# A change to a kernel

A Trainium2 kernel in Tile. Each change is traced through the code before it is run; then its result is given, and at the end why.

## The inputs

From the reference program:

~~~python
D_MODEL = 1024
BATCH = 1
SEQ = 1024
DEPTH = 1
MIX_WIDTH = 512
N_BRANCH = 4
MLA_HEADS = 8
QK_NOPE = 64
QK_ROPE = 32
V_HEAD = 64
Q_LORA = 384
KV_LORA = 256
ROPE_THETA = 10000.0
Q_BLOCK = 128
POOL_WINDOWS = (2, 4, 8, 16)
POOL_GROUP = MIX_WIDTH // 4
SSD_HEADS = 8
SSD_HEADDIM = 64
SSD_GROUPS = 2
SSD_STATE = 64
SSD_CHUNK = 128
CONV_WIDTH = 4
SSD_XBC = SSD_HEADS * SSD_HEADDIM + 2 * SSD_GROUPS * SSD_STATE
LRU_BLOCKS = 8
LRU_BLOCK = MIX_WIDTH // LRU_BLOCKS
LRU_C = 8.0
D_FF = 4 * D_MODEL
PLE_DIM = 256
EPS = 1e-6
SPLIT_SIZES = (Q_LORA, KV_LORA, QK_ROPE,
               MIX_WIDTH,
               MIX_WIDTH, SSD_XBC, SSD_HEADS,
               MIX_WIDTH, MIX_WIDTH,
               N_BRANCH * D_MODEL)
IN_COLS = sum(SPLIT_SIZES)
GRID_W = 64
CTX_LEN = 256
CHUNK = 64
GLA_HEADS = 4
GLA_DK = 64
GLA_DV = 128
GLA_GATE_RANK = 16
GLA_GATE_TAU = 16.0
RET_HEADS = 4
RET_DK = 128
RET_DV = 128
RET_GAMMA_EXP0 = 5
ROPE_BASE = 10000.0
N_EXPERTS = 16
EXPERT_FF = 1408
def setup_inputs(seed=0):
    out = dict(first_inputs(seed))
    for name, value in second_inputs(seed + 1).items():
        if name != "x":
            out[name + "_2"] = value
    return out
def setup_inputs(seed=0):
    import zlib
    import numpy as np
    out = dict(_drawn_inputs(seed))
    spreads = {}
    factors = {'q_norm': 8.0,
     'kv_norm': 8.0,
     'ssd_conv_b': 7.222,
     'lru_conv_b': 3.253,
     'lru_b_a': 64.0,
     'lru_b_i': 64.0,
     'g_ple': 7.845,
     'norm1_w_2': 4.745,
     'gla_gate_b_2': 5.283,
     'gla_norm_w_2': 8.0,
     'ret_norm_w_2': 8.0,
     'norm2_w_2': 6.914}
    for name, (base, spread) in spreads.items():
        noise = np.random.default_rng([zlib.crc32(name.encode()), seed]).standard_normal(out[name].shape)
        drawn = base * np.exp(spread * noise) if base else spread * noise
        out[name] = jnp.asarray(drawn.astype(out[name].dtype))
    for name, factor in factors.items():
        out[name] = (out[name] * factor).astype(out[name].dtype)
    return out
~~~

## The kernel

This version passes the check below. Parts that the changes do not touch are left out, as marked.

~~~python
import math
from contextlib import ExitStack
import numpy as np
import concourse.bass as bass
import concourse.tile as tile
from concourse import mybir
from concourse.bass import ds, ts
from concourse.masks import make_identity
F32 = mybir.dt.float32
F32R = mybir.dt.float32r
BF16 = mybir.dt.bfloat16
I32 = mybir.dt.int32
# ... lines 13 to 21 left out
D = 1024
# ... lines 23 to 27 left out
def emit(tc, I, out, dbg=None):
# ... lines 29 to 32 left out
    const = top.enter_context(tc.tile_pool(name="const", bufs=1))
    dram = top.enter_context(tc.tile_pool(name="dram", bufs=1, space=DRAM))
    bank = {}
    pstack = ExitStack()
    def psum_layout(mm, ax):
        pstack.close()
        bank.update(pool=pstack.enter_context(tc.tile_pool(name="psum", bufs=1, space=PSUM)), mm=mm, ax=ax)
# ... lines 40 to 73 left out
    def split(hi, lo, src, scale=None):
        S.activation(hi, src, AF.Copy, scale=1.0 if scale is None else scale)
        if scale is None:
            V.tensor_sub(lo, src, hi.bitcast(F32))
        else:
            V.scalar_tensor_tensor(lo, src, scale, hi.bitcast(F32), op0=OP.mult, op1=OP.subtract)
# ... lines 80 to 95 left out
    def norm_tile(x, dst, c, row, pool, bufs=2, add=None):
# ... lines 97 to 104 left out
    def bcast_row(pool, src, n, name, bufs=None):
# ... lines 106 to 116 left out
        with tc.tile_pool(name="parp", bufs=1) as pp:
# ... lines 118 to 150 left out
    hh = hs_.enter_context(tc.tile_pool(name="hh", bufs=2))
    wst = ExitStack()
    wp = wst.enter_context(tc.tile_pool(name="wst", bufs=2))
# ... lines 154 to 160 left out
    def fetch_segs(srcs, kt, n):
        hi = wp.tile([128, kt, n], F32R, name="w_hi", tag="wh", bufs=2)
        lo = wp.tile([128, kt, n], F32R, name="w_lo", tag="wl", bufs=2)
        kh = (kt + 1) // 2
        for a in range(0, kt, kh):
# ... lines 166 to 171 left out
            split(hi[:, a:b], lo[:, a:b], r[:, :b - a])
        return hi, lo
# ... lines 174 to 194 left out
    with tc.tile_pool(name="xin", bufs=1) as xp:
# ... lines 196 to 204 left out
        with tc.tile_pool(name="lru", bufs=1) as lp:
# ... lines 206 to 252 left out
        with tc.tile_pool(name="pool", bufs=1) as pp:
# ... lines 254 to 287 left out
        with tc.tile_pool(name="krdt", bufs=1) as kp:
# ... lines 289 to 296 left out
        with tc.tile_pool(name="ssd", bufs=1) as sp:
# ... lines 298 to 415 left out
    def mla():
        with tc.tile_pool(name="mla", bufs=1) as mp, ExitStack() as ctx2:
# ... lines 418 to 449 left out
            np_ = nst.enter_context(tc.tile_pool(name="mlan", bufs=1))
# ... lines 451 to 475 left out
            mp2 = ctx2.enter_context(tc.tile_pool(name="mla2", bufs=1))
# ... lines 477 to 481 left out
            for hg in range(4):
# ... lines 483 to 537 left out
                for s, (i, h) in enumerate(steps):
# ... lines 539 to 546 left out
                    for b in range(0, n, 512):
# ... lines 548 to 556 left out
                        pTs.append(pT)
# ... lines 558 to 563 left out
                    if h == 1:
# ... lines 565 to 569 left out
                        if hg == 3 and i == 3:
                            queue.append(merge_ahead0())
# ... lines 572 to 626 left out
    gp = early.enter_context(tc.tile_pool(name="gst", bufs=1))
# ... lines 628 to 659 left out
    queue.append(gates(gp))
    queue.append(merge_ahead())
# ... lines 662 to 665 left out
    ep = early.enter_context(tc.tile_pool(name="early", bufs=1))
# ... lines 667 to 671 left out
    xrp = fst.enter_context(tc.tile_pool(name="xres", bufs=1, side="right"))
    xres = xrp.tile([128, NT, D], F32, name="xres")
    nrm = fst.enter_context(tc.tile_pool(name="nrm", bufs=1, side="right"))
# ... lines 675 to 679 left out
    with tc.tile_pool(name="merge", bufs=1) as mg:
# ... lines 681 to 717 left out
    for n in ("c_2", "c_ctx_2"):
        t = pm_vec(I[n], n)
        S.activation(t, t, AF.Silu)
        cvec.append(t)
    with tc.tile_pool(name="ff", bufs=1) as fp:
        queue.append(ada(fp))
# ... lines 724 to 776 left out
    dump("x2", xres.rearrange("p i d -> p (i d)"))
# ... lines 778 to 790 left out
    with tc.tile_pool(name="ple", bufs=1) as pl:
# ... lines 792 to 866 left out
    wp = wst.enter_context(tc.tile_pool(name="wst2", bufs=1))
# ... lines 868 to 905 left out
    spool = sm.enter_context(tc.tile_pool(name="small2", bufs=1, side="right"))
# ... lines 907 to 929 left out
    def context():
        with tc.tile_pool(name="ctxh", bufs=1) as hp, ExitStack() as inner:
# ... lines 932 to 939 left out
            cp = inner.enter_context(tc.tile_pool(name="ctx", bufs=1))
# ... lines 941 to 1058 left out
        with tc.tile_pool(name="rrope", bufs=1) as ap:
# ... lines 1060 to 1090 left out
        with tc.tile_pool(name="gtmp", bufs=1) as tp:
# ... lines 1092 to 1108 left out
        with tc.tile_pool(name=f"gla{pr}", bufs=1) as g2:
# ... lines 1110 to 1216 left out
    def retention():
        oT = None
        with tc.tile_pool(name="ret", bufs=1) as rp:
# ... lines 1220 to 1280 left out
            def scores(h, x):
                qT, kT, rv = x
                scs = []
                for g in range(2):
# ... lines 1285 to 1291 left out
                    scs.append(sc)
# ... lines 1293 to 1339 left out
    with tc.tile_pool(name="gla", bufs=1) as gp:
# ... lines 1341 to 1386 left out
        pjp = pj.enter_context(tc.tile_pool(name="proj", bufs=1, side="right"))
# ... lines 1388 to 1390 left out
        queue.append(projections(pjp, cosT, sinT))
# ... lines 1392 to 1403 left out
    rt = fin.enter_context(tc.tile_pool(name="route", bufs=1, side="right"))
# ... lines 1405 to 1408 left out
    rq = rst_.enter_context(tc.tile_pool(name="topk", bufs=1, side="right"))
    x1st = ExitStack()
    rp = x1st.enter_context(tc.tile_pool(name="rout", bufs=1, side="right"))
# ... lines 1412 to 1430 left out
    slot = rt.tile([128, 128], BF16, name="t_io")
    G.iota(slot, pattern=[[1, 128]], base=1, channel_multiplier=0, allow_small_or_imprecise_dtypes=True)
# ... lines 1433 to 1442 left out
    with tc.tile_pool(name="wrt", bufs=1) as tp:
# ... lines 1444 to 1484 left out
    for h in range(2):
        x1 = [rp.tile([128, D], F32, name="x1", bufs=5) for _ in range(4)]
        ss = rp.tile([128, 4, 4], F32, name="q_ss", bufs=2)
        for i in range(4):
            SP.dma_start(x1[i], xfd[h * 512 + i * 128:h * 512 + (i + 1) * 128, :])
        rs = rp.tile([128, 4], F32, name="q_rs", bufs=2)
        def rstd(i):
            r = rs[:, i:i + 1]
            V.tensor_reduce(r, ss[:, i], axis=AX.X, op=OP.add)
            rstd_of(r, r, D)
        wait = []
        for c in range(4):
            w = ahead.pop(0) if ahead else wo(c)
            def part(p, i, k0, k1):
                mm3(p, oT[h], w, k1 - k0, lambda t, k: t[:, k0 + k, i * 128:(i + 1) * 128],
                    lambda t, k: t[:, k0 + k, :], start=k0 == 0, stop=k1 == KD)
            ps = [ps_mm()[:, :256] for _ in range(4)] if h == 0 and c == 0 else None
            if ps:
                for i in range(4):
                    part(ps[i], i, 0, KD - 1)
            for i in range(4):
                if ps:
                    p = ps[i]
                    part(p, i, KD - 1, KD)
                else:
                    p = ps_mm()[:, :256]
                    part(p, i, 0, KD)
                t = rp.tile([128, 256], F32, name="o_t", bufs=3)
                V.tensor_mul(t, p, m2[:, c * 256:(c + 1) * 256])
                xr = x1[i][:, c * 256:(c + 1) * 256]
                (V if c == 3 and h else G).tensor_add(xr, xr, t)
                S.activation(t, xr, AF.Square, accum_out=ss[:, i, c:c + 1])
                wait.append(route(h, i, c, xr))
                if len(wait) > 3:
                    next(wait.pop(0))
                if len(wait) > 2:
                    next(wait[0])
                if c == 3:
                    rstd(i)
                    if h == 0 or i < 3:
                        finish(x1[i], rs[:, i:i + 1], h * 4 + i)
        for _ in range(2):
            for q in wait:
                next(q, None)
        if h == 0:
            mod_row(rp, 0, 5, "m5", dst=m5)
        amod, bmod = rt.tile([128, KD], F32, name="t_am"), rt.tile([128, KD], F32, name="t_bm")
        am = rt.tile([128, 3, KD], F32, name="t_mm")
        for t, src, r in ((am[:, 0], I["b_ada_2"], 4), (amod, modd, 4), (am[:, 1], I["norm2_w_2"], 0),
                          (am[:, 2], I["b_ada_2"], 3), (bmod, modd, 3)):
            SP.dma_start(t, raw(src, r * D, [[KD, 128], [1, KD]]))
        V.tensor_add(amod, amod, am[:, 0])
        V.scalar_tensor_tensor(amod, amod, 1.0, am[:, 1], op0=OP.add, op1=OP.mult)
        V.tensor_add(bmod, bmod, am[:, 2])
        l = lg[:, h * 4:h * 4 + 4]
        V.tensor_mul(l, l, rs[:, :, None].to_broadcast([128, 4, 16]))
        V.tensor_add(l, l, lb[:, None, :].to_broadcast([128, 4, 16]))
    af = rq.tile([128, NT, 16], F32, name="q_af")
    sm_ = rq.tile([128, NT], F32, name="q_sm")
    B = lambda t: t[:, :, None].to_broadcast([128, NT, 16])
    V.tensor_reduce(sm_, lg, axis=AX.X, op=OP.max)
    V.tensor_sub(af, lg, B(sm_))
    S.activation(af, af, AF.Exp)
    V.tensor_reduce(sm_, af, axis=AX.X, op=OP.add)
    V.reciprocal(sm_, sm_)
    V.tensor_mul(af, af, B(sm_))
    afr = rq.tile([128, NT, 16, 8], F32, name="q_afr")
    V.tensor_copy(afr, af[:, :, :, None].to_broadcast([128, NT, 16, 8]))
    aR = rq.tile([128, T], F32, name="q_aR")
    for h in range(2):
        p = ps_ax("q_at")
        for i in range(4):
            P.transpose(p[:, i * 128:(i + 1) * 128], afr[:, h * 4 + i].rearrange("p a b -> p (a b)"), ident)
        if h:
            V.tensor_copy(aR[:, H5(h)], p)
        else:
            S.activation(aR[:, H5(h)], p, AF.Copy)
    finish(x1[3], rs[:, 3:4], 7)
    x1st.close()
    wst.close()
    hs_.close()
    psum_layout(6, 2)
# ... lines 1567 to 1587 stand in the diff
        P.matmul(ps, x[0][:, k], w[0][:, c0:c1], start=k == 0, stop=False)
        P.matmul(ps, x[0][:, k], w[1][:, c0:c1], start=False, stop=False)
        P.matmul(ps, x[1][:, k], w[0][:, c0:c1], start=False, stop=k == last)
    tau = rq.tile([128, 1], I32, name="q_tau")
    G.memset(tau, 0)
    junk = rq.tile([128, T], F32, name="q_junk")
    thr = jk[:, 0:1]
    for d in range(10):
        cnt = rq.tile([128, 1], F32, name="q_cnt", bufs=2)
        dg = rq.tile([128, 1], I32, name="q_dg", bufs=2)
        V.tensor_scalar(junk, aR, thr.bitcast(F32), None, op0=OP.is_ge, op1=OP.add, accum_out=cnt)
        if d < 9:
            tj = rq.tile([128, 1], I32, name="q_tj", bufs=2)
            V.tensor_tensor(tj, tau, jk[:, d + 1:d + 2], op=OP.bitwise_or)
        V.tensor_scalar(cnt, cnt, 127.5, None, op0=OP.is_ge)
        p = ps_ax("q_dgp")
        P.matmul(p[:, 0:1], bo.rearrange("p a b -> p (a b)"), cnt, start=True, stop=True)
        V.tensor_scalar(dg, p[:, 0:1], 1.0, float(1 << (27 - 3 * d)), op0=OP.subtract, op1=OP.mult)
        if d < 9:
            thr = rq.tile([128, 1], I32, name="q_thr", bufs=2)
            V.tensor_tensor(thr, tj, dg, op=OP.bitwise_or)
        V.tensor_tensor(tau, tau, dg, op=OP.bitwise_or)
    p = ps_ax("q_tr")
    P.transpose(p[:, 0:128], tau.bitcast(F32).to_broadcast([128, 128]), ident)
    tb = p[:, 0:128:8][:, :, None].to_broadcast([128, 16, NT])
    m = rq.tile([128, 2, 16, NT], BF16, name="q_m")
    av = af.rearrange("p i e -> p e i")
    V.tensor_tensor(m[:, 0], av, tb, op=OP.is_gt)
    V.tensor_tensor(m[:, 1], av, tb, op=OP.is_equal)
    run = rq.tile([128, 2, 16, NT], BF16, name="q_run")
    flat = lambda t: t.rearrange("p e i -> p (e i)")
    for x in range(2):
        V.tensor_tensor_scan(flat(run[:, x]), flat(reset), flat(m[:, x]), 0.0, op0=OP.mult, op1=OP.add)
    all_ = rq.tile([128, 16, NT], BF16, name="q_all")
    V.tensor_copy(all_, run[:, 0, :, NT - 1:NT].to_broadcast([128, 16, NT]))
    p = ps_ax("q_rk")
    p4 = p[:, 0:256].rearrange("p (x e i) -> p x e i", x=2, e=16)
    for x in range(2):
        o = p[:, x * 128:(x + 1) * 128]
        P.matmul(o, onesb, flat(run[:, x]), start=True, stop=False)
        P.matmul(o, tri1, flat(m[:, x]), start=False, stop=x == 0)
        if x:
            P.matmul(o, onesb, flat(all_), start=False, stop=True)
    u = rq.tile([128, 2, 16, NT], F32, name="q_u")
    V.tensor_mul(u, m, p4)
    V.tensor_add(pos, u[:, 0], u[:, 1])
    a3 = rq.tile([128, 2, NT, 16], F32, name="q_a3")
    V.tensor_copy(vals[:, :, :, 2], af)
    V.tensor_sub(a3[:, 0], af, vals[:, :, :, 2])
    V.tensor_copy(vals[:, :, :, 3], a3[:, 0])
    V.tensor_sub(a3[:, 1], a3[:, 0], vals[:, :, :, 3])
    V.tensor_copy(vals[:, :, :, 4], a3[:, 1])
    def hot(e):
        ohs = []
        for b in range(0, NT, 4):
            oh = mq.tile([128, 4, 128], BF16, name="t_oh", bufs=2)
            V.tensor_tensor(oh, slot[:, None, :].to_broadcast([128, 4, 128]),
                            pos[:, e, b:b + 4, None].to_broadcast([128, 4, 128]), op=OP.is_equal)
            ohs.append(oh)
        return ohs
    def choose(e, ohs):
        p = ps_ax("q_ch")
        for i in range(NT):
            P.matmul(p[:, 0:5], ohs[i // 4][:, i % 4], vals[:, i, e], start=i == 0, stop=i == NT - 1)
        V.tensor_scalar(idx[:, e:e + 1], p[:, 0:1], p[:, 1:2], None, op0=OP.add)
        V.tensor_reduce(gat[:, e:e + 1], p[:, 2:5], axis=AX.X, op=OP.add)
    rst_.close()
    mq = moe.enter_context(tc.tile_pool(name="moe2", bufs=1))
    def gather(e):
        xe = mq.tile([128, D], F32, name="e_x", bufs=1)
        G.indirect_dma_start(out=xe, out_offset=None, in_=h2d,
                             in_offset=bass.IndirectOffsetOnAxis(ap=idx[:, e:e + 1], axis=0))
        return xe
    def turn_x(xe):
        x = (mq.tile([128, KD, 128], F32R, name="e_xh", bufs=2), mq.tile([128, KD, 128], F32R, name="e_xl", bufs=2))
        for b in range(2):
            p = ps_ax("e_xt")
            for j in range(4):
                P.transpose(p[:, j * 128:(j + 1) * 128], xe[:, b * 4 + j::8], ident)
            f = lambda t: t[:, b * 4:b * 4 + 4].rearrange("p j t -> p (j t)")
            t = mq.tile([128, 4, 128], F32, name="e_t", bufs=1)
            V.tensor_mul(t, p.rearrange("p (j t) -> p j t", j=4),
                         amod[:, b * 4:b * 4 + 4, None].to_broadcast([128, 4, 128]))
            G.tensor_add(t, t, bmod[:, b * 4:b * 4 + 4, None].to_broadcast([128, 4, 128]))
            split(f(x[0]), f(x[1]), t.rearrange("p j t -> p (j t)"))
        return x
    def wide(e, which, x, act):
        acc = [ps_mm() for _ in CH]
        src = (I["w_exp_gate_2"], I["w_exp_up_2"])[which][0, e].rearrange("(p j) n -> p (j n)", j=KD)
        for a, n, w in pieces(src, KD * 1408, 1408):
            for (c0, c1), p in zip(CH, acc):
                mmk(p[:, :c1 - c0], x, a // 1408, w, c0, c1, KD - 1)
        for (c0, c1), p in zip(CH, acc):
            if which == 0:
                S.activation(act[:, c0:c1], p[:, :c1 - c0], AF.Silu)
            else:
                V.tensor_mul(act[:, c0:c1], act[:, c0:c1], p[:, :c1 - c0])
    def turn_act(act):
        aT = (mq.tile([128, FFT, 128], F32R, name="e_ah", bufs=1), mq.tile([128, FFT, 128], F32R, name="e_al", bufs=1))
        for b in range(0, FFT, 4):
            n = min(4, FFT - b)
            p = ps_ax("e_at")
            for j in range(n):
                P.transpose(p[:, j * 128:(j + 1) * 128], act[:, b + j::FFT], ident)
            f = lambda t: t[:, b:b + n].rearrange("p j t -> p (j t)")
            split(f(aT[0]), f(aT[1]), p[:, :n * 128])
        return aT
    def down(e, aT):
        acc = [ps_mm() for _ in range(2)]
        src = I["w_exp_down_2"][0, e].rearrange("(p j) n -> p (j n)", j=FFT)
        for a, n, w in pieces(src, FFT * D, 1536):
            for c in range(0, n, 512):
                k, half_ = divmod((a + c) // 512, 2)
                mmk(acc[half_], aT, k, w, c, c + 512, FFT - 1)
        ye = mq.tile([128, D], F32, name="e_y", bufs=1)
        for c, p in enumerate(acc):
            V.scalar_tensor_tensor(ye[:, H5(c)], p, gat[:, e:e + 1], m5[:, H5(c)], op0=OP.mult, op1=OP.mult)
        if e == 15:
            return ye
        G.indirect_dma_start(out=xacc, out_offset=bass.IndirectOffsetOnAxis(ap=idx[:, e:e + 1], axis=0),
                             in_=ye, in_offset=None, compute_op=OP.add)
    def slots_tokens(e):
        o = mq.tile([128, KD, 128], F32R, name="e_ot", tag="e_xh", bufs=2)
        for b in range(0, NT, 4):
            oh = mq.tile([128, 4, 128], F32, name="e_oh", tag="e_t", bufs=1)
            V.tensor_tensor(oh, slot[:, None, :].to_broadcast([128, 4, 128]),
                            pos[:, e, b:b + 4, None].to_broadcast([128, 4, 128]), op=OP.is_equal)
            p = ps_ax("e_op")
            for j in range(4):
                P.transpose(p[:, j * 128:(j + 1) * 128], oh[:, j], ident)
            S.activation(o[:, b:b + 4].rearrange("p j t -> p (j t)"), p, AF.Copy)
        return o
# ... lines 1720 to 1726 stand in the diff
        yh = mq.tile([128, D], F32R, name="y_hi", tag="e_xl", bufs=2)
        yl = mq.tile([128, 1408], F32R, name="y_lo", tag="e_ah", bufs=1)[:, :D]
        for c in range(2):
            split(yh[:, H5(c)], yl[:, H5(c)], ye[:, H5(c)])
        jk = mq.tile([128, 1408], F32, name="z_j", tag="e_act", bufs=1)[:, :D]
        for i in range(NT):
            for c in range(2):
                p = ps_mm()
                P.matmul(p, o[:, i], yh[:, H5(c)], start=True, stop=False)
                P.matmul(p, o[:, i], yl[:, H5(c)], start=False, stop=True)
                V.tensor_add(x2[i][:, H5(c)], x2[i][:, H5(c)], p)
            ssq = mq.tile([128, 1], F32, name="z_ssq", bufs=8)
            S.activation(jk, x2[i], AF.Square, accum_out=ssq)
            rstd_of(ssq, ssq, D)
            if i in (1, 3, 5):
                S.activation(x2[i], x2[i], AF.Copy, scale=ssq)
                G.tensor_mul(x2[i], x2[i], fw)
            else:
                V.scalar_tensor_tensor(x2[i], x2[i], ssq, fw, op0=OP.mult, op1=OP.mult)
            SP.dma_start(out[0, i * 128:(i + 1) * 128, :], x2[i])
    def new_act():
        return mq.tile([128, 1408], F32, name="e_act", bufs=1)
    choose(0, hot(0))
    xs = {0: gather(0)}
    choose(1, hot(1))
    xs[1] = gather(1)
    x, act = turn_x(xs[0]), new_act()
    wide(0, 0, x, act)
    choose(2, hot(2))
    nx = turn_x(xs[1])
    wide(0, 1, x, act)
    for e in range(16):
        if e < 14:
            xs[e + 2] = gather(e + 2)
        aT = turn_act(act)
        if e < 13:
            oh = hot(e + 3)
        if e < 15:
            x, act = nx, new_act()
            wide(e + 1, 0, x, act)
        if e < 13:
            choose(e + 3, oh)
        if e < 14:
            nx = turn_x(xs[e + 2])
        if e == 15:
            o = slots_tokens(15)
        ye = down(e, aT)
        if e < 15:
            wide(e + 1, 1, x, act)
    last(ye, o)
    moe.close()
    fin.close()
    pstack.close()
    top.close()
_INS = ['x', 'p', 'positions', 'g_mix', 'w_in', 'q_norm', 'w_uq', 'kv_norm', 'w_ukv', 'w_pool', 'pool_scale',
        'ssd_conv_w', 'ssd_conv_b', 'ssd_dt_bias', 'ssd_a_log', 'ssd_d', 'ssd_norm', 'lru_conv_w', 'lru_conv_b',
        'lru_w_a', 'lru_b_a', 'lru_w_i', 'lru_b_i', 'lru_lambda', 'w_branch', 'w_out', 'g_mlp', 'w_ff1', 'w_ff2',
        'g_ple', 'w_ple_gate', 'w_ple', 'g_final', 'c_2', 'ctx_2', 'c_ctx_2', 'w_ada_2', 'b_ada_2', 'norm1_w_2',
        'w_in_2', 'gla_gate_w_2', 'gla_gate_b_2', 'ret_decay_logit_2', 'gla_norm_w_2', 'ret_norm_w_2', 'w_out_2',
        'norm2_w_2', 'w_router_2', 'w_exp_gate_2', 'w_exp_up_2', 'w_exp_down_2', 'final_norm_w_2']
def kernel(**inputs):
    import concourse.bacc as bacc
    from concourse.bass_utils import run_bass_kernel_spmd
    nc = bacc.Bacc("TRN2", target_bir_lowering=False, num_devices=1)
    arrays, aps = {}, {}
    for name in _INS:
        a = np.ascontiguousarray(inputs[name])
        arrays[f"in_{name}_dram"] = a
        aps[name] = nc.dram_tensor(f"in_{name}_dram", a.shape, mybir.dt.from_np(a.dtype), kind="ExternalInput").ap()
    out = nc.dram_tensor("out_0_dram", (1, T, D), F32, kind="ExternalOutput").ap()
    with tile.TileContext(nc) as tc:
        emit(tc, aps, out)
    r = run_bass_kernel_spmd(nc, [arrays], core_ids=[0])
    return r.results[0]["out_0_dram"]
~~~

## The check

Each version is built for the chip and then run in the instruction-level simulator with its race detector on. The run must end, and the outputs must be finite and agree with the reference within bounds. A version can fail by a data race, a semaphore race, a deadlock, NaN or inf, wrong values, a read of memory that it has not written, or a refusal by the build. The simulator fills memory that was never written with NaN and refuses most reads of bytes that still belong to an earlier tile. Tile gives a tile its slot at its first write; tiles of one tag take their slots in the order in which the code first writes them, while other ready work may be reordered; a deadlock over slots is found when the kernel is built.

## Change 1, to the kernel above

~~~diff
--- before.py
+++ after.py
@@ -1567,21 +1567,20 @@
     moe = ExitStack()
     mraw = moe.enter_context(tc.tile_pool(name="moe_r", bufs=1))
     mhi = moe.enter_context(tc.tile_pool(name="moe_h", bufs=1))
-    mlo = [moe.enter_context(tc.tile_pool(name=f"moe_l{i}", bufs=1)) for i in range(2)]
     CH = ((0, 512), (512, 1024), (1024, 1408))
     FFT = 11
     count = [0]
-    LO_A = 5
+    RAW, HI = 19, 6
     def pieces(src, width, step):
         for a in range(0, width, step):
             n = min(step, width - a)
-            r = mraw.tile([128, 1536], F32, name="e_raw", bufs=9)
-            hi = mhi.tile([128, 1536], F32R, name="e_hi", bufs=8)
-            q = count[0] % 8 < LO_A
-            lo = mlo[0 if q else 1].tile([128, 1536], F32R, name="e_lo", bufs=LO_A if q else 8 - LO_A)
+            q = f"e_raw{count[0] % RAW}"
+            r = mraw.tile([128, 1536], F32, name="e_raw", tag=q, bufs=1)
+            hi = mhi.tile([128, 1536], F32R, name="e_hi", bufs=HI)
             SP.dma_start(r[:, :n], src[:, a:a + n])
             S.activation(hi[:, :n], r[:, :n], AF.Copy)
             count[0] += 1
+            lo = mraw.tile([128, 1536], F32R, name="e_lo", tag=q, bufs=1)
             (G if count[0] <= 8 or count[0] % 7 == 0 else V).tensor_sub(lo[:, :n], r[:, :n], hi[:, :n].bitcast(F32))
             yield a, n, (hi, lo)
     def mmk(ps, x, k, w, c0, c1, last):
@@ -1720,7 +1719,7 @@
     def last(ye, o):
         x2 = []
         for i in range(NT):
-            x2.append(mraw.tile([128, 1536], F32, name="x2", tag="e_raw", bufs=9)[:, :D])
+            x2.append(mraw.tile([128, 1536], F32, name="x2", tag=f"e_raw{(count[0] + i) % RAW}", bufs=1)[:, :D])
             SP.dma_start(x2[i], xacc[i * 128:(i + 1) * 128, :])
         fw = mq.tile([128, D], F32, name="fw", tag="e_x", bufs=1)
         SP.dma_start(fw, raw(I["final_norm_w_2"], 0, [[0, 128], [1, D]]))
~~~

### Trace

1. The diff, hunk by hunk.
- Hunk 1a removes the pools `moe_l0` and `moe_l1` (tag `e_lo`, 5 and 3 slots) and the constant `LO_A`. It adds `RAW, HI = 19, 6`.
- Hunk 1b gives `r` the tag `e_raw{count[0] % 19}` with `bufs=1`, in place of one tag with 9 slots.
- Hunk 1c takes `e_hi` from 8 slots to 6.
- Hunk 1d allocates `lo` in `mraw`, shape [128, 1536], F32R, under the same tag `q` as `r`, with `bufs=1`, after the increment of `count[0]`.
- Hunk 2 gives `x2[i]` in `last` the tag `e_raw{(count[0] + i) % 19}` with `bufs=1`.
- No PSUM tile, DRAM access pattern or explicit semaphore changes.

2. Space. Each piece tile is 1536 × 4 = 6144 bytes per partition. Before: 9 raw + 8 hi + 5 + 3 lo = 25 slots, 153,600 bytes. After: 19 tags × 1 slot + 6 hi = 25 slots, 153,600 bytes. The total is unchanged, so space does not refuse the build. The count also shows that the change keeps no slots for `lo` alone, beside the 19 tags.

3. Tag of `lo`. `q = f"e_raw{count[0] % RAW}"` is computed before `count[0] += 1` and is not recomputed. By hand:
- First piece: count 0, `q = e_raw0`, `r` and `lo` both under `e_raw0`.
- Second piece: `e_raw1` for both.
- Piece 19: 19 % 19 = 0, `e_raw0` again.
- Per expert, `wide` yields 8 × 1408 / 1408 = 8 pieces twice, and `down` yields 11 × 1024 / 1536 = 7.33, so 8 pieces, the last with n = 11264 − 10752 = 512. That is 24 per expert and 384 in all. The last piece has count 383, 383 % 19 = 3, tag `e_raw3`.
On every trip `r` and `lo` are two distinct tiles under one tag that has one slot.

4. Is `lo` a view of `r`, which would make the subtraction in place? The line is `lo = mraw.tile([128, 1536], F32R, name="e_lo", tag=q, bufs=1)`, a fresh `tile()` call with its own name and dtype. It is not `r.bitcast(F32R)`. It is a second tile and has to be given a slot of its own at its first write.

5. Lifetime on the first piece, tag `e_raw0`, one slot.
- `SP.dma_start(r[:, :n], src[:, a:a + n])` is the first write of `r`, which takes the single slot.
- `S.activation(hi[:, :n], r[:, :n], AF.Copy)` reads `r` and writes `hi` in slot 0 of 6 under `e_hi`. Nothing blocks it.
- `tensor_sub(lo[:, :n], r[:, :n], hi[:, :n].bitcast(F32))`, on GpSimd since `count[0]` is now 1 ≤ 8, is the first write of `lo` and also the last read of `r`.
Can this instruction obtain its slot? `lo` needs the slot of `e_raw0`. That slot is released only after every accessor of `r` has finished, and the `tensor_sub` is one of those accessors. The instruction therefore waits for a release that depends on its own completion. No other slot exists under the tag, because `bufs=1`. The other 18 tags belong to other names and are not lent. Reordering of other ready work cannot break a cycle of one instruction with itself. This is a slot deadlock, reached at the first call `wide(0, 0, x, act)`, on every schedule.

6. Does the late `tile()` call for `lo`, placed after the activation, alter step 5? The slot is given at the first write, not at the call, so the position of the call is immaterial. The write order under the tag is `r` then `lo`, as in the code. `r` still has one pending reader when `lo` asks for the slot, so the cycle stands.

7. Could the failure be a stale read instead? That would need `lo` to take the slot while `r` is still to be read, after which the read of `r` would meet bytes that have passed to another tile. The release of `r` depends on all its accessors, so the hand-over cannot precede the subtraction. The build finds slot deadlocks before any simulation, so a stale read is not reached.

8. `e_hi` with 6 slots. The readers of `hi` are the `tensor_sub` and two matmuls of `mmk`, `P.matmul(ps, x[0][:, k], w[0][:, c0:c1], ...)` and `P.matmul(ps, x[1][:, k], w[0][:, c0:c1], ...)`. `pieces` is a generator, and `for a, n, w in pieces(...)` emits all `mmk` calls of a piece before the next piece is allocated. Piece 6 takes the slot of piece 0, whose matmuls come earlier in the code and do not depend on piece 6. One live `hi` at a time is required and six are present, so this count closes no cycle of its own.

9. Operands of the subtraction. Output `lo` is F32R in SBUF, the inputs are `r` (F32) and `hi` viewed as F32, all starting at partition 0, with equal extents `[:, :n]`. GpSimd touches SBUF only here. VectorE has two SBUF inputs in the same quadrant. The matmul `P.matmul(ps, x[0][:, k], w[1][:, c0:c1], ...)` reads columns below n only: c1 ≤ 1408 in `wide`, and c + 512 ≤ n in `down`. No unwritten column is read.

10. Hunk 2. At `last`, `count[0]` is 384 and 384 % 19 = 4. With `xacc` rows i × 128 over 1024 tokens there are 8 tiles, with tags `e_raw4` to `e_raw11`, all distinct, each of 6144 bytes like the earlier tiles of the tag. The previous holders are the `lo` tiles of pieces 365 to 372 (365 % 19 = 4), whose matmuls precede `last` in the code. All eight `x2[i]` can be live together, and each is written by `SP.dma_start(x2[i], xacc[...])` over `[:, :D]` before `tensor_add` reads it. This hunk is sound, though the build stops before it matters.

11. Removed pools. `mlo` was used in `pieces` only among the printed lines, and that use is gone. The slot waits of `e_lo` go with it and are replaced by the wait of step 5. The name `LO_A` has no remaining printed use.

12. Weighing. Space, operand legality, `e_hi` and the `x2` tags all close. One fault remains, and it is certain on every schedule: the `tensor_sub` that first writes `lo` needs the only slot of tag `q`, which `r` holds until that same instruction has read it. It occurs on the first piece of expert 0 and on each piece after. The forecast is a slot deadlock, reported when the kernel is built.

Verdict before the run: it deadlocks (chance of passing: 4 in 100).

### Result

The version deadlocked.

~~~text
DeadlockException: Deadlock detected!
Tile e_lo_24344 (needed by I-24345, InstTensorTensor from kernel.py::1584) is waiting for a slot of tag 'e_raw0' of pool 'moe_r' (bufs=1); all of that tag's slots are held by e_raw_24340.
Tile e_lo_24359 (needed by I-24360, InstTensorTensor from kernel.py::1584) is waiting for a slot of tag 'e_raw1' of pool 'moe_r' (bufs=1); all of that tag's slots are held by e_raw_24355.
Tile e_lo_24374 (needed by I-24375, InstTensorTensor from kernel.py::1584) is waiting for a slot of tag 'e_raw2' of pool 'moe_r' (bufs=1); all of that tag's slots are held by e_raw_24370.
Tile e_lo_24389 (needed by I-24390, InstTensorTensor from kernel.py::1584) is waiting for a slot of tag 'e_raw3' of pool 'moe_r' (bufs=1); all of that tag's slots are held by e_raw_24385.
Tile e_lo_24404 (needed by I-24405, InstTensorTensor from kernel.py::1584) is waiting for a slot of tag 'e_raw4' of pool 'moe_r' (bufs=1); all of that tag's slots are held by e_raw_24400.
Tile e_lo_24419 (needed by I-24420, InstTensorTensor from kernel.py::1584) is waiting for a slot of tag 'e_raw5' of pool 'moe_r' (bufs=1); all of that tag's slots are held by e_raw_24415.
Tile e_hi_24431 (needed by I-24433, InstActivation from kernel.py::1581) is waiting for a slot of tag 'e_hi' (without tag= or offset=, a tile's tag is its name) of pool 'moe_h' (bufs=6); all of that tag's slots are held by e_hi_24341, e_hi_24356, e_hi_24371, e_hi_24386, e_hi_24401, e_hi_24416.
Tile t_oh_25090 (needed by I-25091, InstTensorTensor from kernel.py::1643) is waiting for a slot of tag 't_oh' (without tag= or offset=, a tile's tag is its name) of pool 'moe2' (bufs=2); all of that tag's slots are held by t_oh_24652, t_oh_24654.
If the tiles on a line above must be live at the same time, raise bufs= for their tag or give some of them another tag.
  line 1796, in kernel: with tile.TileContext(nc) as tc:
~~~

## Trying a fix

Step 5 found it: `e_lo_24344` needs the single slot of `e_raw0`, held by `e_raw_24340`, which I-24345 itself still reads; `e_raw1` to `e_raw5` repeat this. The `e_hi` and `t_oh` lines are likely consequences. `lo` needs another of the 19 slots.

~~~diff
--- before.py
+++ after.py
@@ -1575,5 +1575,5 @@
         for a in range(0, width, step):
             n = min(step, width - a)
-            q = f"e_raw{count[0] % RAW}"
+            q = f"e_raw{2 * count[0] % RAW}"
             r = mraw.tile([128, 1536], F32, name="e_raw", tag=q, bufs=1)
             hi = mhi.tile([128, 1536], F32R, name="e_hi", bufs=HI)
@@ -1581,4 +1581,5 @@
             S.activation(hi[:, :n], r[:, :n], AF.Copy)
             count[0] += 1
+            q = f"e_raw{(2 * count[0] - 1) % RAW}"
             lo = mraw.tile([128, 1536], F32R, name="e_lo", tag=q, bufs=1)
             (G if count[0] <= 8 or count[0] % 7 == 0 else V).tensor_sub(lo[:, :n], r[:, :n], hi[:, :n].bitcast(F32))
~~~

Piece k now uses tags 2k and 2k + 1 modulo 19. Its `r` follows `lo` of piece k - 10, and its `lo` follows `r` of piece k - 9, so each wait points to earlier code. Space stays 25 slots, 153,600 bytes. The `x2` tags remain eight distinct ones, whose holders are last used before `last`. A second fault behind the `t_oh` line is the remaining risk, and a small one. Chance of passing: 90 in 100.

The patched version passed the check.

The run confirms that the build ends without a deadlock, and the `e_hi` and `t_oh` waits went with the cycle; it was a simulator run, not one on a chip. The patch cures the fault. It gives up one slot per piece: `r` and `lo` take two of the 19 slots, so a piece's load waits for the matmuls ten pieces back. The `x2` hunk passed with the rest and was not tested alone.

## Why change 1 failed

The deciding rule comes from Tile's slot allocation: a tile takes a slot of its tag at its first write, and the holder keeps its slot until all its accessors finish. Here the instruction that makes that write is one of them. Before the change, `lo` had the pools `moe_l0` and `moe_l1` to itself, so its first write never waited for the slot of the `r` that it reads.

On a chip. The build stops while the instructions are being ordered, so no program exists and nothing reaches a chip.

The trace in hindsight. The forecast was right. Step 5 decided it, and steps 3 and 4 supplied the shared tag. The counts hold: 25 slots and 153,600 bytes on both sides, 384 pieces, `x2` on `e_raw4` to `e_raw11`. Step 8 stands although `e_hi` appears in the message: the patched version keeps `HI` at 6, so that wait was a consequence. The result bears out step 7: a deadlock at build, no stale read. Step 10 took eight tiles from `SEQ` = 1024, as `NT` is not printed. The patched version keeps the `x2` tags, but their previous holders are now `r` and `lo` tiles of pieces 374 to 376 and 382 to 383, all last used before `last`.

To carry over. When a change moves a tile under another tile's tag, work out the tag with the counter's value at that line, and check that some slot of the tag can come free before the instruction that first writes the new tile has run; a tile which that instruction reads still holds its slot. Giving the two tiles alternate tags of one rotation worked here; a second `tile()` call on the same `bufs=1` tag is not an in-place view.
